# A change to a kernel

A Trainium2 kernel in raw Bass. Each change is traced through the code before it is run; then its result is given, and at the end why.

## The inputs

From the reference program:

~~~python
D_MODEL = 1024
BATCH = 1
SEQ = 512
DEPTH = 2
N_MIXERS = 2
N_A_LAYERS = (DEPTH + N_MIXERS - 1) // N_MIXERS
N_B_LAYERS = DEPTH // N_MIXERS
SSM_EXPAND = 2
D_INNER = SSM_EXPAND * D_MODEL
HEAD_DIM = 64
N_HEADS = D_INNER // HEAD_DIM
N_GROUPS = 4
HEADS_PER_GROUP = N_HEADS // N_GROUPS
D_STATE = 128
SSM_CONV = 4
CONV_DIM = D_INNER + 2 * N_GROUPS * D_STATE
D_IN_PROJ = 2 * D_INNER + 2 * N_GROUPS * D_STATE + N_HEADS
CHUNK = 128
DT_MIN = 0.001
DT_MAX = 0.1
CONV_KERNEL = 31
D_FF = -(-8 * D_MODEL // (3 * 256)) * 256
EPS = 1e-5
DEPTH_2 = 1
A_Q_HEADS = 8
A_KV_HEADS = 2
A_GROUP = A_Q_HEADS // A_KV_HEADS
WINDOW = 128
BLOCK = 128
B_HEADS = 4
B_VDIM = 2 * HEAD_DIM
A_WIDTH = A_Q_HEADS * HEAD_DIM
B_WIDTH = B_HEADS * B_VDIM
D_FF_2 = 256 * ((8 * D_MODEL // 3 + 255) // 256)
ROPE_THETA = 10000.0
EPS_2 = 1e-6
N_MOD = 9
NEG = -1e30
IN_COLS = sum(SPLIT_SIZES)
SPLIT_POINTS = tuple(int(v) for v in np.cumsum(SPLIT_SIZES)[:-1])
_drawn_inputs = setup_inputs
def setup_inputs(seed=0):
    out = dict(first_inputs(seed))
    for name, value in second_inputs(seed + 1).items():
        if name != "x":
            out[name + "_2"] = value
    return out
def setup_inputs(seed=0):
    import zlib
    import numpy as np
    out = dict(_drawn_inputs(seed))
    spreads = {}
    factors = {'cv_norm': 2.712,
     'cv_b_pw1': 6.397,
     'cv_dw_b': 3.545,
     'cv_ln_b': 6.996,
     'cv_b_pw2': 4.243,
     'b_mod_2': 3.29,
     'norm_ffn1_2': 8.0,
     'norm_mix_2': 8.0,
     'qn_a_2': 8.0,
     'kn_a_2': 22.417,
     'sink_a_2': 8.0,
     'qn_b_2': 8.0,
     'kn_b_2': 8.0,
     'lam_q1_2': 64.0,
     'lam_k1_2': 64.0,
     'lam_q2_2': 8.0,
     'lam_k2_2': 8.0,
     'subln_b_2': 64.0,
     'norm_ffn2_2': 24.181}
    for name, (base, spread) in spreads.items():
        noise = np.random.default_rng([zlib.crc32(name.encode()), seed]).standard_normal(out[name].shape)
        drawn = base * np.exp(spread * noise) if base else spread * noise
        out[name] = __import__('jax').numpy.asarray(drawn.astype(out[name].dtype))
    for name, factor in factors.items():
        out[name] = (out[name] * factor).astype(out[name].dtype)
    return out
~~~

## The kernel

This version passes the check below. Parts that the changes do not touch are left out, as marked.

~~~python
from contextlib import ExitStack
import numpy as np
import concourse.bass as bass
from concourse import mybir
F32 = mybir.dt.float32
F32R = mybir.dt.float32r
I32 = mybir.dt.int32
ACT = mybir.ActivationFunctionType
ALU = mybir.AluOpType
AX = mybir.AxisListType
MUL, ADD, SUB, MAX, MIN = ALU.mult, ALU.add, ALU.subtract, ALU.max, ALU.min
P = 128
T = 512
NT = 8
# ... lines 15 to 67 left out
GROUPS = [[0, 1]] + [list(range(a, a + 4)) for a in range(2, FF, 4)]
CHUNK0 = {"mamba": 0, "f0": 57, "conv": 123, "f1": 147, "f2": 213, "mix": 279, "f3": 329}
HEAD = 4
def hi_on_act(c):
# ... lines 72 to 94 stand in the diff
    return {"u": 4 * g + i, "b": 16 + g, "c": 20 + g}[what]
def mixer_order():
    slots = [[] for _ in range(31)]
    lins = [("q", 0), ("k", 0), ("v", 0), ("q", 1), ("k", 1), ("v", 1), ("ga", 0), ("ga", 1), ("ga", 2), ("ga", 3),
            ("q", 2), ("k", 2), ("v", 2), ("ga", 4), ("ga", 5), ("ga", 6), ("q", 3), ("k", 3), ("v", 3), ("ga", 7)]
    lins += [("gb", m) for m in range(NT)] + [("ba", m) for m in range(NT)]
    for s, (n, i) in enumerate(lins[:31]):
        slots[s].append(("l", n, i))
        if n in "qkv":
            slots[s].append((n + "0", n, i))
    slots[0].append(("q2", "qa", 3))
    for t in range(4):
        units = [(t, qb) for qb in range(4)] + [(t + 4, qb) for qb in range(4)]
        for u in range(0, 12, 2):
            s = slots[6 * t + u // 2]
# ... lines 110 to 112 left out
        slots[6 * t + 6].append(("oA", t, 0))
# ... lines 114 to 140 left out
class Steps:
# ... lines 142 to 145 left out
    def at(self, *key):
        if self.known is None:
            return None, 0
        name, n = self.known[key]
        return self.sems[name], n
    def note(self, key, value):
        self.made[key] = value
    def noted(self, *key):
        return self.made[key]
# ... lines 155 to 166 left out
    def wait_ge(self, sem, value):
        if value > 0 and value > self.passed.get(id(sem), 0):
            self.passed[id(sem)] = value
            self.e.wait_ge(sem, value)
def build(nc, dram, steps):
    at, noted = steps.at, steps.noted
    stream = []
    with ExitStack() as ctx:
# ... lines 175 to 201 left out
        s_vec, s_cst, s_pos, s_mix, s_lam = sem("s_vec"), sem("s_cst"), sem("s_pos"), sem("s_mix"), sem("s_lam")
# ... lines 203 to 207 left out
        tmp = [tmpm[:, i, :] for i in range(4)]
        rs = [rsm[:, i, :] for i in range(2)]
        acc0 = summ[:, :]
        def V(name, j=0):
            return vec[:, VOFF[name] + j:VOFF[name] + j + 1]
# ... lines 213 to 217 left out
        def ps(*key):
            return banks[noted("bank", *key)][:, :]
        def cols(a, j):
            return a[:, j:j + 1]
# ... lines 222 to 224 left out
        def alloc(n):
            a = place[0]
            place[0] += n
            assert place[0] <= NA, (place[0], NA)
            return arena[:, a:a + n]
        xs = [[alloc(T) for _ in range(4)] for _ in range(2)]
        Bf, Cf = [alloc(T) for _ in range(2)], [alloc(T) for _ in range(2)]
        zs = [alloc(T) for _ in range(4)]
        a0 = place[0]
        xdt = alloc(4 * T).rearrange("p (c n) -> p c n", c=4)
        xdj = [alloc(3 * P).rearrange("p (c n) -> p c n", c=3) for _ in range(2)]
        Btok = alloc(3 * P)
        Ist = alloc(3 * T).rearrange("p (c n) -> p c n", c=3)
        place[0], a1 = a0, place[0]
        dt_v, dt_u, dt_s, dt_s2, dt_q, dt_dt, dt_dg = (alloc(P) for _ in range(7))
# ... lines 240 to 246 stand in the diff
        smallv = alloc(8)
        place[0] = 0
        ff_t = [alloc(T) for _ in range(4)]
        mod_ring = [alloc(P * NT) for _ in range(3)]
        silu_t = alloc(P * NT)
        crow = arena[:, NA - P * NT:NA]
        place[0] = 0
        W = K - 1 + T + 2
        xp = [alloc(W) for _ in range(NT)]
        cv = [alloc(T) for _ in range(NT)]
        wlo = alloc(8 * K)
        cgl = [alloc(T) for _ in range(3)]
        csq = alloc(T)
# ... lines 260 to 263 left out
        qa = [alloc(T) for _ in range(4)]
        ka, va = alloc(T), alloc(T)
        qkb = [[alloc(T) for _ in range(3)] for _ in range(2)]
# ... lines 267 to 281 left out
        X_AT = {("ka", 0): sa[4], ("va", 0): sa[5], ("qa", 0): sa[6], ("qa", 1): sa[7], ("qa", 2): sa[3], ("qa", 3): sa[2]}
# ... lines 283 to 285 left out
        DST = {("ka", 0): ka, ("va", 0): va} | {("qa", t): qa[t] for t in range(4)}
        for hd in range(4):
            DST |= {(n, hd): qkb[hd % 2][i] for i, n in enumerate("qkv")}
        hcw, hcb, lam = der[:, 0:96], der[:, 96:120], der[:, 120:124]
# ... lines 290 to 293 left out
        def small(*key):
            i = SMALL.setdefault(key, len(SMALL))
            assert i < 34
            return smallm[:, i, :]
# ... lines 298 to 319 left out
        conv_list = [conv_tile(x) for x in mamba_order() if x[0] in ("u", "b", "c")]
# ... lines 321 to 351 left out
        def pe_program(e):
# ... lines 353 to 355 left out
            def bank(key, of):
                n = turn[of] = turn.get(of, -1) + 1
                b = of[n % len(of)]
# ... lines 359 to 363 left out
            def weights(tile):
                c, j = divmod(len(stream), CT)
                stream.append(tile)
                if c == 0 and j == 0:
                    w.wait_ge(*at("split", 0, "half"))
                if j == (4 if c == 0 else 0):
# ... lines 370 to 378 stand in the diff
                        e.matmul(b, wh, XH[:, x, :], start=i == 0, stop=False)
                        e.matmul(b, wh, XL[:, x, :], start=False, stop=False)
                        p = e.matmul(b, wl, XH[:, x, :], start=False, stop=i == len(slots) - 1)
                        marks = [("used", c)] if ends else []
                        if i == len(slots) - 1:
                            marks.append(("sum", *key))
                            steps.note(("chunk", *key), c)
                        if marks:
                            p.then_inc(*did(*marks))
            X8 = list(range(8))
            ALL, LIN, TR, SY, LO = tuple(range(8)), (0, 1, 2), (3, 4), (5, 6, 7), (0, 1, 2, 3)
# ... lines 390 to 395 left out
            def sum_of(s, of, second=False):
                b = bank((s, "f"), of)
                w.wait_ge(*at("acc", s, 6))
                token_sums(b, acc0, one, True, False)
                w.wait_ge(*at("sq", s, 7))
                token_sums(b, tmp[3], one, False, True).then_inc(*did(("sum", s, "f")))
                if second:
                    b = bank((s, "f2"), of)
                    w.wait_ge(*at("acc2", s, 6))
                    token_sums(b, rs[1], one, True, False)
                    w.wait_ge(*at("sq2", s, 7))
                    token_sums(b, tmp[1], one, False, True).then_inc(*did(("sum", s, "f2")))
            def spread(key, v, of, n=1):
                b = bank(key, of)
                for c in range(4):
                    for g in range(n):
                        p = e.matmul(b[g * P // n:(g + 1) * P // n, c * P:(c + 1) * P],
                                     v[:, c * n + g:c * n + g + 1].broadcast_to([P, P // n]), ident, start=True, stop=True)
                p.then_inc(*did(("sum", *key)))
            def turned(key, src, n, of):
                b = bank(key, of)
# ... lines 417 to 419 left out
            def mamba():
                def tile(m):
                    return column("ssm_w_in", 0, 16 + m)
# ... lines 423 to 435 stand in the diff
                    for c in range(4):
                        p = e.matmul(b[:, c * P:(c + 1) * P], ident[:, 32 * c + n:32 * c + n + 1].broadcast_to([P, P]), acs,
                                     start=True, stop=True)
# ... lines 439 to 446 left out
                for what, g, i in mamba_order():
                    par = g % 2
                    if what in ("u", "b", "c"):
                        m = conv_tile((what, g, i))
                        if m not in FIRST:
                            linear([("u", m)], [tile(m)], X8, raw_x, LIN)
                    elif what == "z":
                        linear([("z", 4 * g + i)], [column("ssm_w_in", 0, 4 * g + i)], X8, raw_x, LIN)
                    elif what == "o":
                        linear([("o", g, i)], [[wt("ssm_w_out", 0, 4 * g + j, i) for j in range(4)]],
                               [8 + 4 * par + j for j in range(4)], lambda j: ("x", "g", 4 * g + j), LIN)
                    elif what == "dec":
                        b = bank(("dec", 0), TR)
# ... lines 460 to 463 left out
                        p.then_inc(*did(("sum", "dec", 0)))
                        b = bank(("dec", 1), TR)
                        w.wait_ge(*at("dg"))
                        e.matmul(b[:, 0:P], ones, dt_dg, start=True, stop=True).then_inc(*did(("sum", "dec", 1)))
                    elif what == "A":
                        b = bank(("cb", g), TR)
                        w.wait_ge(*at("uv", 16 + g))
                        w.wait_ge(*at("uv", 20 + g))
                        for c in range(4):
                            cc = slice(c * P, (c + 1) * P)
                            p = e.matmul(b[:, cc], Bf[par][:, cc], Cf[par][:, cc], start=True, stop=True)
# ... lines 475 to 483 stand in the diff
                            for j in ((0, 1) if what == "B" else (2, 3)):
                                w.wait_ge(*at("uv", 4 * g + j))
                                turned(("xt", g, j), xs[par][j], 4, TR)
# ... lines 487 to 489 left out
                    elif what == "E":
                        n = 8 * g + i
                        if i % 2 == 0:
                            Y = bank(("Y", g, i // 2), SY)
                        half, col = slice(64 * (i % 2), 64 * (i % 2) + 64), slice(64 * i, 64 * i + 64)
                        w.wait_ge(*at("xdt", g, 3))
                        w.wait_ge(*at("I", g, 2))
                        w.wait_ge(*at("E", n))
                        w.wait_ge(*at("D", n))
                        for c in range(4):
                            cc = slice(c * P, (c + 1) * P)
                            p = e.matmul(Y[half, cc], xdt[:, c, col], de[2 * (i % 2)][:, cc], start=True, stop=c == 0)
                            if c:
                                p = e.matmul(Y[half, cc], Ist[:, c - 1, col], de[2 * (i % 2) + 1][:, cc], start=False, stop=True)
                        p.then_inc(*did(("Y", n)))
# ... lines 505 to 516 left out
            def ffn(n):
# ... lines 518 to 522 left out
                if n == 3:
                    sum_of("s6", ALL)
                    w.wait_ge(*at("rstd", "s6"))
# ... lines 526 to 528 left out
                if n < 2:
                    s = ("s1", "s3")[n]
                    sum_of(s, ALL)
                    w.wait_ge(*at("rstd", s))
# ... lines 533 to 546 left out
            def final_norm():
                sum_of("s4", ALL, True)
                w.wait_ge(*at("rstd", "s4b"))
                spread(("s4", "w2"), small("s4b"), ALL)
                spread(("s4", "w"), small("s4"), ALL)
            def conformer():
# ... lines 553 to 570 left out
                w.wait_ge(*at("rstd", "s2"))
# ... lines 572 to 596 left out
                token_sums(b, tmp[(NT - 1) % 2], one, False, True).then_inc(*did(("sum", "var", 0)))
# ... lines 598 to 608 left out
            def mixer():
# ... lines 610 to 613 left out
                w.wait_ge(*at("rstd", "s5"))
                spread(("s5", "w"), small("s5"), ALL)
                w.wait_ge(s_mix, 32)
                def tiles(n, i):
# ... lines 618 to 621 left out
                for what, n, i in mixer_order():
# ... lines 623 to 667 left out
                    elif what == "sB":
                        hd, qb = n, i
                        q, k, _ = qkb[hd % 2]
# ... lines 671 to 687 left out
                    elif what == "nB":
                        b = bank(("of", n), MIX)
                        w.wait_ge(*at("osq", n))
                        token_sums(b, eB[1], one, True, True).then_inc(*did(("sum", "of", n)))
                    elif what == "mB":
                        w.wait_ge(*at("rstd", "ob", n))
# ... lines 694 to 706 left out
        def act_program(e):
# ... lines 708 to 720 left out
            def sum_squares(s, m):
                v, gain, j = SUMS[s]
                w.wait_ge(*h_at(v, m))
                if gain:
                    if m == 0 and BEFORE[s]:
                        w.wait_ge(*at(*BEFORE[s]))
                    A(XH[:, m, :], h[:, m, :], ACT.Copy, scale=V(gain, j + m)).then_inc(*did(("xhi", s, m)))
# ... lines 728 to 731 left out
                else:
                    if m > 2:
                        w.wait_ge(*at("acc", s, m - 2))
                    A(tmp[2 + m % 2], h[:, m, :], ACT.Square).then_inc(*did(("sq", s, m)))
                if s == "s4":
# ... lines 737 to 739 left out
                    A(rs[1] if m == 0 else tmp[m % 2], h[:, m, :], ACT.Square, scale=g).then_inc(*did(("sq2", s, m)))
            def root(key, out, of, eps, scale):
                w.wait_ge(*at("sum", *of))
                A(out, ps(*of)[:, 0:out.shape[1]], ACT.Sqrt, bias=eps_col(eps), scale=scale).then_inc(*did(("sd", *key), ("free", *of)))
            def widen(out, of, key):
                w.wait_ge(*at("sum", *of))
                A(out, ps(*of), ACT.Copy).then_inc(*did(key, ("free", *of)))
            def sqrt_table():
                A(junk, eps_col(EPS), ACT.Sqrt)
            def mamba():
                w.wait_ge(*at("junk"))
                A(junk, junkm[:, 1:2], ACT.Sqrt)
                for m in range(NT):
# ... lines 753 to 763 left out
                    sum_squares("s0", m)
                w.wait_ge(s_vec, 16)
                w.wait_ge(s_cst, 16)
                root(("s0",), small("s0")[:, 0:4], ("s0", "f"), EPS, 1.0 / (P * NT))
                widen(rs[0], ("s0", "w"), ("r", "s0"))
                w.wait_ge(*at("dec_u"))
                A(dt_u, dt_u, ACT.Exp).then_inc(*did(("exp_u",)))
                A(smallv[:, 0:1], V("a_log"), ACT.Exp).then_inc(*did(("exp_a",)))
                holds, due = [], []
                def th(key):
                    n = len(holds)
                    if n >= 2:
                        w.wait_ge(*at("th_free", *holds[n - 2]))
                    holds.append(key)
# ... lines 778 to 806 stand in the diff
                    if j == 0:
                        if g:
                            w.wait_ge(*at("sum", "gq", g - 1))
                        A(acc0, zs[j], ACT.Square).then_inc(*did(("gsq", g, j)))
                    else:
                        A(th(("sq", g, j)), zs[j], ACT.Square).then_inc(*did(("gsq", g, j)))
                for what, g, i in mamba_order():
                    par = g % 2
                    if what not in ("E", "o", "D"):
# ... lines 816 to 819 left out
                        conv(m, done)
                        done += 1
                    elif what == "z":
# ... lines 823 to 829 stand in the diff
                        w.wait_ge(*at("acs"))
                        A(dt_s, acs, ACT.Exp, bias=acs[:, P - 1:P], scale=-1.0).then_inc(*did(("eacs",)))
                    elif what == "dec":
                        w.wait_ge(*at("sum", "dec", 0))
                        A(tokv.rearrange("p k c n -> p (k c n)"), ps("dec", 0)[:, 0:3 * P], ACT.Copy).then_inc(
                            *did(("tokv",), ("free", "dec", 0)))
                        w.wait_ge(*at("sum", "dec", 1))
                        A(eT, blocks4(ps("dec", 1)[:, 0:P]), ACT.Exp).then_inc(*did(("eT",), ("free", "dec", 1)))
# ... lines 838 to 842 left out
                    elif what == "D":
                        w.wait_ge(*at("st", g, 3))
                        if g:
                            w.wait_ge(*at("Y", 8 * g - 1))
                        A(Ist[:, 0, :], ps("S", g, 0), ACT.Copy).then_inc(*did(("I", g, 0), ("free", "S", g, 0)))
                        head(8 * g)
                        head(8 * g + 1)
                    elif what == "E":
# ... lines 851 to 853 left out
                            squares(g, i // 2 - 1)
                    elif what == "F":
                        squares(g, 3)
# ... lines 857 to 863 stand in the diff
                            w.wait_ge(*at("gn", g, j))
                            A(XH[:, 8 + 4 * par + j, :], zs[j], ACT.Copy).then_inc(*did(("xhi", "g", 4 * g + j)))
                    if what in ("E", "o", "D"):
# ... lines 867 to 871 left out
            def ffn(n):
# ... lines 873 to 877 left out
                if n < 2:
# ... lines 879 to 884 left out
                    if n == 0:
                        w.wait_ge(s_c, 16)
                        A(silu_t, crow, ACT.Tanh, scale=0.5).then_inc(*did(("c_t",)))
# ... lines 888 to 890 left out
                def pair(g, i, j):
                    t = ff_t[j % 4]
                    if n < 2:
# ... lines 894 to 896 left out
                        A(t, tmp[j % 2], ACT.Tanh, scale=0.5).then_inc(*did(("ft", n, j)))
                    else:
# ... lines 899 to 901 left out
                        A(t, ps("gate", n, j), ACT.Tanh, scale=0.5).then_inc(*did(("ft", n, j)))
# ... lines 903 to 943 left out
            def final_norm():
# ... lines 945 to 947 left out
                A(v, v, ACT.Sqrt, bias=eps_col(EPS2), scale=1.0 / (P * NT)).then_inc(*did(("sd", "s4b")))
                widen(rs[0], ("s4", "w"), ("r", "s4"))
                spread_rows(2, ("s4", "w2"))
            def spread_rows(n, of):
                o = {1: 24, 2: 0, 3: 48}[n]
                bias = modv[:, o:o + 8]
                w.wait_ge(*at("mods", o // NT))
                for j in range(NT):
                    w.wait_ge(*at("nrm", n, j))
                    A(XH[:, j, :], tmp[j % 2], ACT.Identity, bias=cols(bias, j)).then_inc(*did(("xhi", f"n{n}", j)))
            def tables(k):
# ... lines 959 to 968 left out
                if k == 3:
                    w.wait_ge(*at("lam_s"))
                    A(lam[:, 0:2], lam[:, 0:2], ACT.Exp).then_inc(*did(("lam_e",)))
            def conformer():
# ... lines 973 to 979 left out
                def taps(i):
                    for k in range(TAPS[i]):
# ... lines 982 to 987 left out
                        A(gl, ident, ACT.Copy, scale=wlo[:, 8 * k + i:8 * k + i + 1]).then_inc(*did(("diag", i, k)))
                for i in range(NT):
# ... lines 990 to 995 left out
                    A(g, g, ACT.Tanh, bias=cols(hb, i), scale=0.5).then_inc(*did(("cgt", i)))
                    if TAPS[i]:
# ... lines 998 to 1000 left out
                        A(fh[:, a0:a0 + K - 1 + T], xp[i][:, 0:K - 1 + T], ACT.Copy).then_inc(*did(("xp_hi", i)))
# ... lines 1002 to 1039 left out
            def mixer():
# ... lines 1041 to 1052 left out
                    out = A(X_AT[n, i], ps(n, i), ACT.Copy, **({} if scale is None else {"scale": scale}))
# ... lines 1054 to 1059 left out
                for what, n, i in mixer_order():
                    if what == "l":
                        round_weights(n, i)
                        if n in ("ga", "gb"):
                            w.wait_ge(*at("sum", n, i))
                            if n == "ga":
                                dst = sa[i]
                                if i >= 2:
                                    w.wait_ge(*at("y", *SA_BEFORE[i]))
                            else:
                                dst = gb[i]
# ... lines 1071 to 1090 left out
                    elif what == "sA":
# ... lines 1092 to 1097 left out
                        A(v[:, 3:4], V("sink", hd), ACT.Exp, bias=v[:, 1:2]).then_inc(*did(("xA", hd, qb)))
                    elif what == "vA":
# ... lines 1100 to 1105 left out
                        A(rs[u % 2][:, 0:m], ps("vA", hd, qb)[:, 0:m], ACT.Copy).then_inc(*did(("pT", hd, qb), ("free", "vA", hd, qb)))
# ... lines 1107 to 1110 left out
                    elif what == "sB":
# ... lines 1112 to 1114 left out
                        for t in range(2):
                            if t == 0 and hd + qb:
                                w.wait_ge(*at("sum", "tB", *((hd, qb - 1) if qb else (hd - 1, 3))))
                            if t == 1 and hd + qb:
                                w.wait_ge(*(at("eB", hd, qb - 1) if qb else at("sum", "of", hd - 1)))
# ... lines 1120 to 1137 left out
                    elif what == "mB":
                        w.wait_ge(*at("on", n))
                        A(XH[:, 12 + n, :], tmp[2], ACT.Copy).then_inc(*did(("xhi", "ob", n)))
# ... lines 1141 to 1153 left out
            e.dma_start(cst[:, :], dram["cst"]).then_inc(s_cst, 16)
# ... lines 1155 to 1162 left out
        def dve_program(e):
# ... lines 1164 to 1166 left out
            def STT(out, a, s, b, op0, op1):
                return e.scalar_tensor_tensor(out=out, in0=a, scalar=s, in1=b, op0=op0, op1=op1)
# ... lines 1169 to 1173 left out
            def sum_squares(s, m):
                v, gain, j = SUMS[s]
                if gain:
                    w.wait_ge(*at("xhi", s, m))
                    w.wait_ge(*h_at(v, m))
                    STT(XL[:, m, :], h[:, m, :], V(gain, j + m), XH[:, m, :].bitcast(F32), MUL, SUB).then_inc(*did(("x", s, m)))
                if 1 <= m < NT - 1:
                    w.wait_ge(*at("sq", s, m))
                    if m > 1:
                        w.wait_ge(*at("acc", s, m - 1))
                    TT(acc0, acc0, tmp[2 + m % 2], ADD).then_inc(*did(("acc", s, m)))
                    if s == "s4":
# ... lines 1186 to 1188 left out
                        TT(rs[1], rs[1], tmp[m % 2], ADD).then_inc(*did(("acc2", s, m)))
            def invert(key, v):
                w.wait_ge(*at("sd", *key))
                e.reciprocal(v, v).then_inc(*did(("rstd", *key)))
            def add_h(v, m, key, scale=None, bias=None):
# ... lines 1194 to 1198 left out
                if bias is not None:
                    STT(h[:, m, :], ps(*key), bias, h[:, m, :], ADD, ADD).then_inc(*marks)
                elif scale is not None:
                    STT(h[:, m, :], ps(*key), scale, h[:, m, :], MUL, ADD).then_inc(*marks)
                else:
                    TT(h[:, m, :], h[:, m, :], ps(*key), ADD).then_inc(*marks)
            def mamba():
                e.memset(junkm[:, 1:2], 1.0).then_inc(*did(("junk",)))
                for m in range(NT):
# ... lines 1208 to 1218 left out
                    sum_squares("s0", m)
                w.wait_ge(s_vec, 16)
                w.wait_ge(s_cst, 16)
# ... lines 1222 to 1229 stand in the diff
                for c in range(4):
                    d = TT(dt_v[32 * c:32 * c + 32, :], b[0:32, c * P:(c + 1) * P], r[0:32, c * P:(c + 1) * P], MUL)
                d.then_inc(*did(("free", "dt", 0)))
                own()
                TS(dt_v, dt_v, V("dt_bias"), None, ADD).then_inc(*did())
                own()
                STT(dt_u, dt_v, -1.0, dt_v, MUL, MIN).then_inc(*did(("dec_u",)))
                def decays():
# ... lines 1238 to 1247 left out
                    for k in (15, 13, 11, 9, 7, 5, 3):
                        own()
                        STT(dt_q, dt_q, 1.0 / k, dt_s2, ADD, MUL).then_inc(*did())
                    own()
                    STT(dt_q, dt_q, 1.0, dt_s, ADD, MUL).then_inc(*did())
                    TS(dt_dt, dt_v, 0.0, None, MAX).then_inc(*did())
                    own()
                    STT(dt_dt, dt_q, 2.0, dt_dt, MUL, ADD).then_inc(*did())
# ... lines 1256 to 1259 left out
                    own()
                    e.tensor_tensor_scan(acs, ones, dt_v, 0.0, MUL, ADD).then_inc(*did(("acs",)))
                    own()
# ... lines 1263 to 1277 stand in the diff
                def gates():
                    if due["u"]:
                        m, n = due["u"]
                        due["u"] = None
                        dst = xs[m // 4 % 2][m % 4] if m < 16 else (Bf, Cf)[m >= 20][m % 2]
                        w.wait_ge(*at("ct", m))
                        g = m // 4 if m < 16 else m % 4
                        if g >= 2:
                            if m < 16:
# ... lines 1287 to 1299 stand in the diff
                def tokens(g, j):
                    hh = 8 * g + 2 * j
                    w.wait_ge(*at("sum", "xt", g, j))
                    w.wait_ge(*at("tokv"))
                    if g:
                        w.wait_ge(*at("Y", 8 * g - 1))
                    TT(pairs(xdt[:, :, j * P:(j + 1) * P]), ps("xt", g, j).rearrange("p (c k n) -> p c k n", c=4, k=2),
                       tokv[:, 0, :, hh:hh + 2].unsqueeze(3).broadcast_to([P, 4, 2, 64]), MUL).then_inc(
# ... lines 1308 to 1311 left out
                    TT(pairs(xdj[j % 2]), pairs(xdt[:, 0:3, j * P:(j + 1) * P]),
                       tokv[:, 1, 0:3, hh:hh + 2].unsqueeze(3).broadcast_to([P, 3, 2, 64]), MUL).then_inc(*did(("xd", g, j)))
                def head(n):
# ... lines 1315 to 1321 stand in the diff
                    if j:
                        w.wait_ge(*at("gsq", g, j))
                        if j > 1:
# ... lines 1325 to 1327 left out
                        TT(acc0, acc0, tmp[noted("th", "sq", g, j)], ADD).then_inc(*did(("gacc", g, j), ("th_free", "sq", g, j)))
                for what, g, i in mamba_order():
                    par = g % 2
                    if what not in ("u", "b", "c", "z", "E", "o", "D"):
# ... lines 1332 to 1334 left out
                        done += 1
                    elif what == "z":
                        m = 4 * g + i
# ... lines 1338 to 1344 stand in the diff
                        decays()
                    elif what == "o":
                        add_h(1 + g, i, ("o", g, i))
# ... lines 1348 to 1351 left out
                    elif what in "BC":
                        for j in ((0, 1) if what == "B" else (2, 3)):
                            tokens(g, j)
                    elif what == "D":
                        for c in (1, 2):
                            w.wait_ge(*at("I", g, c - 1))
# ... lines 1358 to 1360 left out
                            TT(Ist[:, c, :], Ist[:, c, :], ps("S", g, c), ADD).then_inc(*did(("I", g, c), ("free", "S", g, c)))
                        head(8 * g)
                        head(8 * g + 1)
                    elif what == "E":
# ... lines 1365 to 1368 left out
                        if i % 2:
                            j = i // 2
                            X = xs[par][j]
                            w.wait_ge(*at("zv", 4 * g + j))
                            w.wait_ge(*at("Y", 8 * g + i))
                            STT(X, X, V("d", 4 * g + j), ps("Y", g, j), MUL, ADD).then_inc(*did(("free", "Y", g, j)))
                            own()
                            STT(zs[j], X, 0.5, zs[j], MUL, MUL).then_inc(*did(("gz", g, j)))
                    elif what == "F":
                        squares(g, 3)
                    elif what == "H":
                        w.wait_ge(*at("sd", "gq", g))
# ... lines 1381 to 1390 stand in the diff
                        gates()
                for m in range(NT):
                    add_h(4, m, ("o", 3, m))
                    sum_squares("s1", m)
            def spread_rows(n, of, gain, v):
                o = {1: 24, 2: 0, 3: 48}[n]
                bias = modv[:, o:o + 8]
                w.wait_ge(*at("gain_f"))
                w.wait_ge(*at("sum", *of))
                for j in range(NT + 1):
                    if j < NT:
# ... lines 1402 to 1404 left out
                        STT(tmp[j % 2], h[:, j, :], cols(gain, j), ps(*of), MUL, MUL).then_inc(
                            *did(("nrm", n, j), *((("free", *of),) if j == NT - 1 else ())))
                    if j:
                        i = j - 1
                        w.wait_ge(*at("xhi", f"n{n}", i))
                        STT(XL[:, i, :], tmp[i % 2], cols(bias, i), XH[:, i, :].bitcast(F32), ADD, SUB).then_inc(
# ... lines 1411 to 1420 left out
            def ffn(n):
                if n == 0:
                    w.wait_ge(*at("c_t"))
                    STT(crow, silu_t, 1.0, crow, ADD, MUL).then_inc(*did())
# ... lines 1425 to 1438 left out
                def pair(g, i, j):
                    t, y = ff_t[j % 4], tmp[j % 2]
                    w.wait_ge(*at("sum", "gate", n, j))
                    if n < 2:
                        TT(y, ps("gate", n, j), r, MUL).then_inc(*did(("fy", n, j), ("free", "gate", n, j)))
                        w.wait_ge(*at("ft", n, j))
                        STT(y, t, 1.0, y, ADD, MUL).then_inc(*did())
                        w.wait_ge(*at("sum", "up", n, j))
                        own()
                        STT(t, ps("up", n, j), 0.5, r, MUL, MUL).then_inc(*did(("free", "up", n, j)))
                        own()
                        TT(t, t, y, MUL).then_inc(*did(("fa", n, j)))
                    else:
                        w.wait_ge(*at("ft", n, j))
                        STT(t, t, 1.0, ps("gate", n, j), ADD, MUL).then_inc(*did(("free", "gate", n, j)))
                        w.wait_ge(*at("sum", "up", n, j))
                        own()
                        STT(t, t, 0.5, ps("up", n, j), MUL, MUL).then_inc(*did(("fa", n, j), ("free", "up", n, j)))
# ... lines 1457 to 1467 left out
                scale = None if n < 2 else gains[(None, None, 0, 2)[n]][1]
# ... lines 1469 to 1495 left out
            def final_norm():
# ... lines 1497 to 1506 left out
                TT(v2, v2, v1, MUL).then_inc(*did(("rstd", "s4b")))
                spread_rows(2, ("s4", "w2"), gain_f, 17)
            def stream_normed():
                w.wait_ge(*at("r", "s4"))
                for j in range(NT):
                    STT(h[:, j, :], h[:, j, :], V("final_norm", j), rs[0], MUL, MUL).then_inc(*did(("h", 18, j)))
            def tables(k):
# ... lines 1514 to 1518 left out
                if k in (1, 2):
# ... lines 1520 to 1528 left out
                    STT(r, t_n, -c1, t_pos, MUL, ADD).then_inc(*did())
# ... lines 1530 to 1551 left out
            def conformer():
# ... lines 1553 to 1580 left out
                ready = set()
# ... lines 1582 to 1665 left out
            def mixer():
# ... lines 1667 to 1674 left out
                def rotate(n, i):
                    x, dst = X_AT[n, i], DST[n, i]
# ... lines 1677 to 1685 left out
                for what, n, i in mixer_order():
                    if what == "l" and n in ("ga", "gb"):
                        dst = sa[i] if n == "ga" else gb[i]
# ... lines 1689 to 1799 left out
        def _(e):
            pe_program(e)
        @block.scalar
        def _(e):
            act_program(e)
        @block.vector
        def _(e):
            dve_program(e)
        @block.gpsimd
        def _(e):
            pool_program(e)
        @block.sync
        def _(e):
# ... lines 1813 to 1817 left out
    for t, (name, i, rows, cols) in enumerate(stream):
# ... lines 1819 to 1884 left out
~~~

## The check

Each version is built for the chip and then run in the instruction-level simulator with its race detector on. The run must end, and the outputs must be finite and agree with the reference within bounds. A version can fail by a data race, a semaphore race, a deadlock, NaN or inf, wrong values, a read of memory that it has not written, or a refusal by the build. The simulator fills memory that was never written with NaN and refuses most reads of bytes that still belong to an earlier tile.

## Change 1, to the kernel above

~~~diff
--- before.py
+++ after.py
@@ -72,23 +72,23 @@
     if c < CHUNK0["f0"]:
         return c >= 25 and c % 2 == 1
     return not any(CHUNK0[f] <= c < CHUNK0[f] + 12 for f in ("f0", "f1", "f2", "f3"))
-FIRST = (16, 20, 0, 1, 2)
+FIRST = (16, 20, 0, 1, 2, 3)
 def mamba_order():
-    yield from (("b", 0, 0), ("c", 0, 0), ("u", 0, 0), ("dt", 0, 0), ("u", 0, 3), ("A", 0, 0), ("u", 0, 1), ("z", 0, 0),
-                ("dec", 0, 0), ("u", 0, 2), ("z", 0, 1), ("B", 0, 0), ("z", 0, 2), ("C", 0, 0), ("z", 0, 3), ("D", 0, 0),
+    yield from (("b", 0, 0), ("c", 0, 0), ("dt", 0, 0), ("u", 0, 0), ("z", 0, 0), ("A", 0, 0), ("u", 0, 1), ("dec", 0, 0),
+                ("u", 0, 2), ("z", 0, 1), ("B", 0, 0), ("u", 0, 3), ("z", 0, 2), ("C", 0, 0), ("z", 0, 3), ("D", 0, 0),
                 ("b", 1, 0), ("E", 0, 0), ("E", 0, 1), ("c", 1, 0), ("E", 0, 2), ("E", 0, 3), ("u", 1, 0), ("E", 0, 4),
-                ("E", 0, 5), ("u", 1, 1), ("E", 0, 6), ("E", 0, 7), ("u", 1, 2), ("F", 0, 0), ("H", 0, 0), ("u", 1, 3),
-                ("I", 0, 0), ("A", 1, 0))
+                ("E", 0, 5), ("u", 1, 1), ("E", 0, 6), ("E", 0, 7), ("F", 0, 0), ("u", 1, 2), ("A", 1, 0), ("H", 0, 0),
+                ("u", 1, 3), ("I", 0, 0))
     for g in (1, 2):
         yield from (("z", g, 0), ("B", g, 0), ("z", g, 1), ("C", g, 0), ("z", g, 2), ("D", g, 0), ("z", g, 3),
                     ("E", g, 0), ("o", g - 1, 0), ("E", g, 1), ("b", g + 1, 0), ("E", g, 2), ("o", g - 1, 1), ("E", g, 3),
                     ("c", g + 1, 0), ("E", g, 4), ("o", g - 1, 2), ("E", g, 5), ("u", g + 1, 0), ("E", g, 6),
-                    ("o", g - 1, 3), ("E", g, 7), ("u", g + 1, 1), ("F", g, 0), ("o", g - 1, 4), ("H", g, 0),
-                    ("u", g + 1, 2), ("o", g - 1, 5), ("I", g, 0), ("A", g + 1, 0), ("u", g + 1, 3), ("o", g - 1, 6),
+                    ("o", g - 1, 3), ("E", g, 7), ("F", g, 0), ("u", g + 1, 1), ("o", g - 1, 4), ("A", g + 1, 0),
+                    ("H", g, 0), ("u", g + 1, 2), ("o", g - 1, 5), ("I", g, 0), ("u", g + 1, 3), ("o", g - 1, 6),
                     ("o", g - 1, 7))
     yield from (("z", 3, 0), ("B", 3, 0), ("z", 3, 1), ("C", 3, 0), ("z", 3, 2), ("D", 3, 0), ("z", 3, 3), ("E", 3, 0),
                 ("o", 2, 0), ("E", 3, 1), ("o", 2, 1), ("E", 3, 2), ("E", 3, 3), ("o", 2, 2), ("E", 3, 4), ("E", 3, 5),
-                ("o", 2, 3), ("E", 3, 6), ("E", 3, 7), ("o", 2, 4), ("F", 3, 0), ("o", 2, 5), ("H", 3, 0), ("o", 2, 6),
+                ("o", 2, 3), ("E", 3, 6), ("E", 3, 7), ("F", 3, 0), ("o", 2, 4), ("o", 2, 5), ("H", 3, 0), ("o", 2, 6),
                 ("I", 3, 0), ("o", 2, 7))
 def conv_tile(step):
     what, g, i = step
@@ -240,7 +240,6 @@
         place[0] = a1
         cbm = alloc(T)
         de = [alloc(T) for _ in range(4)]
-        xpads = [alloc(3 + T + 1) for _ in range(2)]
         acs = alloc(P)
         tokv = alloc(3 * P).rearrange("p (k c n) -> p k c n", k=3, c=4)
         eT = alloc(P).rearrange("p (c n) -> p c n", c=4)
@@ -370,9 +369,11 @@
                     w.wait_ge(*at("split", c))
                 s = c % NSPL
                 return WH[:, s, j * P:(j + 1) * P], WL[:, s, j * P:(j + 1) * P], c, j == CT - 1
-            def linear(keys, tiles, slots, ready, of):
+            def linear(keys, tiles, slots, ready, of, between=None):
                 bs = [bank(k, of) for k in keys]
                 for i, x in enumerate(slots):
+                    if between:
+                        between(i)
                     for key, b, t in zip(keys, bs, tiles):
                         wh, wl, c, ends = weights(t[i])
                         w.wait_ge(*at(*ready(i)))
@@ -423,13 +424,18 @@
                 def raw_x(i):
                     return "x", "s0", i
                 dts = [("ssm_w_in", 0, ((k * P, P),), ((5120, 32),)) for k in range(NT)]
-                linear([("dt", 0), ("u", 16), ("u", 20), ("u", 0)], [dts, tile(16), tile(20), tile(0)], X8, raw_x, ALL)
-                w.wait_ge(s_cst, 16)
-                sum_of("s0", ALL)
-                w.wait_ge(*at("rstd", "s0"))
-                spread(("s0", "w"), small("s0"), ALL)
+                def factor(i):
+                    if i == NT - 2:
+                        w.wait_ge(s_cst, 16)
+                        sum_of("s0", ALL)
+                    if i == NT - 1:
+                        w.wait_ge(*at("rstd", "s0"))
+                        spread(("s0", "w"), small("s0"), ALL)
+                linear([("dt", 0), ("u", 16), ("u", 20), ("u", 0)], [dts, tile(16), tile(20), tile(0)], X8, raw_x, ALL,
+                       factor)
                 linear([("u", 1)], [tile(1)], X8, raw_x, ALL)
                 linear([("u", 2)], [tile(2)], X8, raw_x, ALL)
+                linear([("u", 3)], [tile(3)], X8, raw_x, (5,))
                 def head(n):
                     b = bank(("p", n), TR)
                     w.wait_ge(*at("acs"))
@@ -475,9 +481,9 @@
                         p.then_inc(*did(("sum", "cb", g)))
                         turned(("Bt", g), Bf[par], 3, TR)
                     elif what in "BCD":
-                        if what == "B":
+                        if what == "C":
                             S = [bank(("S", g, c), SY) for c in range(3)]
-                        else:
+                        if what != "B":
                             for j in ((0, 1) if what == "C" else (2, 3)):
                                 states(g, j)
                         if what in "BC":
@@ -778,29 +784,30 @@
                     steps.note(("th", *key), 2 + n % 2)
                     return tmp[2 + n % 2]
                 def conv(m, n):
-                    x, acc = xpads[n % 2], tmp[n % 2]
+                    acc = tmp[n % 2]
                     if n >= 2:
                         w.wait_ge(*at("uv", conv_list[n - 2]))
                     w.wait_ge(*at("xp", m))
                     w.wait_ge(*at("half"))
-                    A(acc, x[:, 3:3 + T], ACT.Identity, bias=cols(hcb, m), scale=cols(hcw, 72 + m)).then_inc(*did(("ca", m)))
+                    A(acc, ps("u", m), ACT.Identity, bias=cols(hcb, m), scale=cols(hcw, 72 + m)).then_inc(*did(("ca", m)))
                     due.append((m, acc))
                 def gate():
                     while due:
                         m, acc = due.pop()
                         w.wait_ge(*at("cd", m))
-                        A(th(("u", m)), acc, ACT.Tanh).then_inc(*did(("ct", m)))
+                        A(ps("u", m), acc, ACT.Tanh).then_inc(*did(("ct", m)))
                 done = 0
                 def head(n):
-                    D, E = de[2 * (n % 2)], de[2 * (n % 2) + 1]
+                    D = de[2 * (n % 2)]
                     w.wait_ge(*at("sum", "p", n))
                     if n >= 2:
                         w.wait_ge(*at("Y", n - 2))
                     for c in range(4):
                         cc = slice(c * P, (c + 1) * P)
-                        A(D[:, cc], ps("p", n)[:, cc], ACT.Relu, bias=tokv[:, 2, c, n:n + 1], scale=-1.0)
-                    A(E, ps("p", n), ACT.Exp).then_inc(*did(("eE", n), ("free", "p", n)))
+                        d = A(D[:, cc], ps("p", n)[:, cc], ACT.Relu, bias=tokv[:, 2, c, n:n + 1], scale=-1.0)
+                    d.then_inc(*did())
                     w.wait_ge(s_act, did.n)
+                    A(ps("p", n), ps("p", n), ACT.Exp).then_inc(*did(("eE", n)))
                     A(D, D, ACT.Exp, scale=-1.0).then_inc(*did(("eD", n)))
                 def squares(g, j):
                     w.wait_ge(*at("gz", g, j))
@@ -823,7 +830,7 @@
                         m = 4 * g + i
                         round_weights("z", m)
                         w.wait_ge(*at("zr", m))
-                        A(th(("z", m)), zs[i], ACT.Tanh, scale=0.5).then_inc(*did(("zt", m)))
+                        A(ps("z", m), zs[i], ACT.Tanh, scale=0.5).then_inc(*did(("zt", m)))
                     elif what == "o":
                         round_weights("o", g, i)
                     elif what == "dt":
@@ -857,7 +864,6 @@
                     elif what == "H":
                         root(("gq", g), small("gq", g)[:, 0:4], ("gq", g), EPS, 1.0 / 512)
                     elif what == "I":
-                        widen(rs[1], ("qw", g), ("gr", g))
                         if g >= 2:
                             w.wait_ge(*at("sum", "o", g - 2, 7))
                         for j in range(4):
@@ -1222,8 +1228,6 @@
                 TS(hcw, Vs("conv_w", 0, 96), 0.5, None, MUL)
                 TS(hcb, Vs("conv_b", 0, 24), 0.5, None, MUL).then_inc(*did(("half",)))
                 invert(("s0",), small("s0")[:, 0:4])
-                for k in range(2):
-                    e.memset(xpads[k][:, 0:3], 0.0).then_inc(*did(("pad", k)))
                 r, b = rs[0], ps("dt", 0)
                 w.wait_ge(*at("sum", "dt", 0))
                 w.wait_ge(*at("r", "s0"))
@@ -1263,15 +1267,14 @@
                     TS(dt_dg, ident, acs[:, P - 1:P], None, MUL).then_inc(*did(("dg",)))
                 due = {"u": None, "z": None}
                 def conv(m, n):
-                    x, acc = xpads[n % 2], tmp[n % 2]
+                    x, acc = ps("u", m), tmp[n % 2]
                     w.wait_ge(*at("sum", "u", m))
-                    if n >= 2:
-                        w.wait_ge(*at("cd", conv_list[n - 2]))
-                    TT(x[:, 3:3 + T], ps("u", m), r, MUL).then_inc(*did(("xp", m), ("free", "u", m)))
+                    TT(x, x, r, MUL).then_inc(*did(("xp", m)))
                     gates()
                     w.wait_ge(*at("ca", m))
+                    w.wait_ge(*at("xp", m))
                     for k in range(3):
-                        d = STT(acc, x[:, k:k + T], cols(hcw, 24 * k + m), acc, MUL, ADD)
+                        d = STT(acc[:, 3 - k:T], x[:, 0:T - 3 + k], cols(hcw, 24 * k + m), acc[:, 3 - k:T], MUL, ADD)
                         d.then_inc(*did(*((("cd", m),) if k == 2 else ())))
                         own()
                     due["u"] = (m, n)
@@ -1287,13 +1290,12 @@
                                 w.wait_ge(*at("gz", g - 2, m % 4))
                             else:
                                 w.wait_ge(*at("Y", 8 * (g - 2) + 7))
-                        STT(dst, tmp[noted("th", "u", m)], 1.0, tmp[n % 2], ADD, MUL).then_inc(*did(("uv", m), ("th_free", "u", m)))
+                        STT(dst, ps("u", m), 1.0, tmp[n % 2], ADD, MUL).then_inc(*did(("uv", m), ("free", "u", m)))
                     if due["z"] is not None:
                         m = due["z"]
                         due["z"] = None
                         w.wait_ge(*at("zt", m))
-                        STT(zs[m % 4], tmp[noted("th", "z", m)], 1.0, zs[m % 4], ADD, MUL).then_inc(
-                            *did(("zv", m), ("th_free", "z", m)))
+                        STT(zs[m % 4], ps("z", m), 1.0, zs[m % 4], ADD, MUL).then_inc(*did(("zv", m), ("free", "z", m)))
                 done = 0
                 def pairs(a):
                     return a.rearrange("p c (k n) -> p c k n", k=2)
@@ -1315,7 +1317,9 @@
                     C = Cf[n // 8 % 2]
                     D, E = de[2 * (n % 2)], de[2 * (n % 2) + 1]
                     w.wait_ge(*at("eE", n))
-                    TT(E, E, C, MUL).then_inc(*did(("E", n)))
+                    if n >= 2:
+                        w.wait_ge(*at("Y", n - 2))
+                    TT(E, ps("p", n), C, MUL).then_inc(*did(("E", n), ("free", "p", n)))
                     w.wait_ge(*at("eD", n))
                     TT(D, D, cbm, MUL).then_inc(*did(("D", n)))
                 def squares(g, j):
@@ -1338,7 +1342,7 @@
                         w.wait_ge(*at("sum", "z", m))
                         if g:
                             w.wait_ge(*at("x", "g", m - 4))
-                        TT(zs[i], ps("z", m), r, MUL).then_inc(*did(("zr", m), ("free", "z", m)))
+                        TT(zs[i], ps("z", m), r, MUL).then_inc(*did(("zr", m)))
                         gates()
                         due["z"] = m
                     elif what == "dt":
@@ -1381,10 +1385,11 @@
                         v = small("gq", g)[:, 0:4]
                         e.reciprocal(v, v).then_inc(*did(("grs", g)))
                     elif what == "I":
-                        w.wait_ge(*at("gr", g))
+                        w.wait_ge(*at("sum", "qw", g))
                         for j in range(5):
                             if j < 4:
-                                STT(zs[j], zs[j], V("gate_norm", 4 * g + j), rs[1], MUL, MUL).then_inc(*did(("gn", g, j)))
+                                STT(zs[j], zs[j], V("gate_norm", 4 * g + j), ps("qw", g), MUL, MUL).then_inc(
+                                    *did(("gn", g, j), *((("free", "qw", g),) if j == 3 else ())))
                             if j:
                                 low(8 + 4 * par + j - 1, zs[j - 1], ("g", 4 * g + j - 1))
                     if what in ("E", "o", "D"):
~~~

### Trace

**Step 1. The diff, hunk by hunk.**
- `FIRST` gains conv tile 3. `mamba_order` changes: `dt` precedes `u 0`, `u 0 3` moves before `z 0 2`, `F` comes earlier, and `A g+1` precedes `H g`.
- `xpads` and its pad memsets go.
- `linear` gets `between`. `factor` puts the s0 sum before trip 6 and the s0 spread before trip 7. `u 3` gets its own linear on `(5,)`.
- The S banks are taken at `C` instead of `B`.
- ACT conv reads `ps("u", m)`. The u and z tanh results go into PSUM in place. The head's Exp works in place in `ps("p", n)`.
- ACT's `widen(rs[1], ("qw", g), ...)` goes, and DVE reads `ps("qw", g)`.
- DVE conv scales u in place, uses shifted slices, and frees the u, z, p and qw banks later.

**Step 2. First banks.** ALL hands out eight banks in order: dt 0, u16 1, u20 2, u0 3, s0 f 4, s0 w 5, u1 6, u2 7. `linear` takes its four banks before the loop, so the order matches the old one. u3 on `(5,)` follows s0 w, whose free comes from `widen(rs[0], ("s0", "w"), ...)`. That ACT step waits only for the spread, issued before trip 7. While groups are open in banks 0 to 3, the inserted matmuls write banks 4 and 5. The Trainium skill's PSUM page limits a clear by a group's first matmul to its own 2 KiB bank, so the open sums keep their bits.

**Step 3. Can `factor` stall the PE for ever?** At i=6 it waits for `("acc", s, 6)` and `("sq", s, 7)`. The printed part of the ACT and DVE m-loops waits on h, xhi, sq and acc only. By then 24 tiles have been consumed, which is chunks 0 to 2, since mamba's 57 chunks hold 456 tiles, 8 each. At i=7, `rstd s0` needs ACT's root and DVE's invert. Neither printed chain waits for the dt or u sums; `sum dt` is waited for after the invert. The weight-split lines inside those loops are left out, so a wait there on a later `used` cannot be inspected. No printed cycle exists.

**Step 4. Conv arithmetic.** The old padded tap read `x[:, k:k+T]` with three zeros in front, so output t used u[t+k-3]. New k=0 takes `acc[:, 3:512]` with `x[:, 0:509]`; k=1 takes `acc[:, 2:]` with 510; k=2 takes `acc[:, 1:]` with 511. Lengths agree and the omitted columns added zero. ACT starts acc with tap 3 over all 512 columns, so nothing is unwritten.

**Step 5. Conv ordering in the u bank.** PE marks the sum, DVE scales in place and marks `xp`, and ACT waits on `xp` and writes acc, marking `ca`. DVE waits on `ca` and its own `xp`, then runs three STTs with `own()` between. ACT waits on `cd` and writes tanh over x. DVE waits on `ct`, reads, and marks `uv` and free. Could ACT and DVE meet in that bank? Every handover has a wait. Each DVE instruction has one PSUM input (x or ps), with r, acc or tmp in SBUF. All elements are fp32, legal for PSUM writes. acc reuse is held by `at("uv", conv_list[n - 2])`.

**Step 6. z.** DVE writes `zs[i]` from ps z and marks `zr`. ACT waits on it and overwrites the bank, marking `zt`; DVE waits and frees. The same closure holds.

**Step 7. The `th` ring.** It now serves only `("sq", g, j)`, whose `th_free` stands on the `gacc` add. Its first use of tmp[2] and tmp[3] follows ACT's root on s0 f, which follows the PE read of tmp[3] and, through `acc s0 6`, DVE's reads of tmp[2].

**Step 8. First-group banks.** z0 takes LIN bank 0 after dt's free. At `A 0`, cb takes bank 3 and needs u0's free. DVE does that in `gates()` inside step z0, after `sum z 0`, which PE issued before `A`. Bt takes bank 4 after s0 f. The dec pair takes 3 and 4 and xt follows. z1 uses bank 1 after u16, z2 bank 2 after u20. S at `C` takes 5, 6, 7 and needs u3, u1, u2. u3 is freed in step z2's `gates()`, and PE issues z2 before `C`. Taking S at `B` would have met u3 too early; `if what == "C"` closes this.

**Step 9. Heads.** The last relu increments, ACT waits for `did.n`, then Exp rewrites p. The ACT queue is strict FIFO, so the earlier relus precede it. DVE waits on `eE` and on `Y n-2` before writing E, which protects PE's older reads of that de slot. p is freed by the E multiply. Could that delay lock PE? Bank p n+2 needs E n, which needs Y n-2, issued earlier. No cycle appears for the two TR banks.

**Step 10. Gate norm.** DVE waits on `sum qw` directly and reads qw as its only PSUM input. Free is marked at j=3, the last read. `rs[1]` is not read in this path any more. No printed line still waits on `gr` or `pad`.

**Step 11. `A g+1` before `H g`.** Bf and Cf of the next group have their `uv` through steps b and c already. In DVE order cbm is rewritten after `E 7`. One danger remains: if gq sits in TR, the sequence cb, Bt, gq puts gq on cb's bank, so PE at `H` waits for cb's free. Should ACT copy Bt at `A`, PE would wait for ACT at the TR bank after gq's. The lines that choose gq's banks and the reader of Bt are both left out. Nothing printed establishes either half.

**Step 12. dt region.** `dt_*` covers 7*128 = 896 columns from a0, while xdt spans 2048, so Btok at `A 0` does not touch dt_dg. xdt is first written at `B`, after `sum xt`, which PE issues after the dec matmul that reads dt_dg. That order holds.

**Step 13. Weighing.** Every printed hazard closes. The riskiest new access is ACT's tanh into `ps("u", m)`, closed by `w.wait_ge(*at("cd", m))` before it and `ct` after it. The residual risk is a deadlock around Bt and gq on lines not shown. The forecast is a pass, with deadlock as the leading alternative.

Verdict before the run: it passes the check (chance of passing: 60 in 100).

### Result

The version passed the check. It also gave the right result on a Trainium2 chip.

## Why change 1 passed

A near version deadlocked:

~~~text
DeadlockException: Deadlock detected!
simulate(): machine quiescent with 24 timeline(s) still parked — deadlock:
  core 0 I-12341: parked on SemWait { wait: SyncWait { sync_type: semaphore, id: 102, ant_name: Some("s_dve"), wait_mode: sem_ge_imm, wait_value: Some(79), wait_reg: None }, receive_overhead_ns: 8 }
  core 0 I-15262: parked on SemWait { wait: SyncWait { sync_type: semaphore, id: 100, ant_name: Some("s_pe"), wait_mode: sem_ge_imm, wait_value: Some(19), wait_reg: None }, receive_overhead_ns: 7 }
[cut]
~~~

From that version to this one:

~~~diff
--- before.py
+++ after.py
@@ -482,7 +482,7 @@
                         turned(("Bt", g), Bf[par], 3, TR)
                     elif what in "BCD":
-                        if what == "B":
+                        if what == "C":
                             S = [bank(("S", g, c), SY) for c in range(3)]
-                        else:
+                        if what != "B":
                             for j in ((0, 1) if what == "C" else (2, 3)):
                                 states(g, j)
~~~

The fragile place is group 0's accumulation banks. `linear([("u", 3)], [tile(3)], X8, raw_x, (5,))` parks the u 3 product in bank 5, and the product now stays there until the tanh has been used: `("free", "u", m)` sits on the multiply in `gates()`. SY is `(5, 6, 7)`, so the first S bank is bank 5 too. DVE first handles u 3 after step B and frees it in z 2's `gates()`.

With `if what == "C"`, PE issues the xt turns of B and z 2's product before it asks for bank 5, so DVE can reach that free.

The near version asked at B. PE would wait there for u 3's free before issuing xt, while DVE, at B, waits in `tokens` for `("sum", "xt", g, j)` before it can convolve u 3.

The message fits. PE's increments are 3 chunk ends, s0 f, s0 w, four sums, u 1, u 2, u 3, z 0, cb, Bt, two dec and z 1. That makes 18, counting one for Bt, so xt 0 0 is the awaited 19 on `s_pe`. The wait for `s_dve` 79 may be PE's on u 3's free or ACT's on u 3's `xp`; DVE marks both only after step B's `tokens`. The message does not name the engines. The deciding rule, issue order against bank reuse, comes from the code.

The trace in hindsight. The forecast was right. Step 8 decided it: it put u 3 in bank 5, traced its free to z 2's `gates()`, and said that taking S at `B` "would have met u3 too early", which is the near version's deadlock. Step 13 named the tanh into `ps("u", m)` as the riskiest access, where the S bank is the one that a run shows breaking. Step 11's doubt about gq and Bt rested on left-out lines; the pass shows no such deadlock. Step 3 left unseen weight-split waits open, and they do not stall this version. Step 9's bank argument also leaned on left-out head lines.

To carry over. When a change keeps a value in its PSUM bank for longer, find the step where the consumer now frees it, and check that the PE asks for that bank again only after issuing everything the consumer awaits on the way there.
